# A change to a kernel

A Trainium2 kernel in Tile. Each change is traced through the code before it is run; then its result is given, and at the end why.

## The inputs

From the reference program:

~~~python
D_MODEL = 2048
BATCH = 1
SEQ = 256
DEPTH = 2
DEC_BATCH = 8
DEC_SEQ = 4
PAST_LEN = 2048
PAGE_SIZE = 128
N_META = 16
CONV_K = 4
CHUNK = 64
MIX_W = D_MODEL
GROUP_W = MIX_W // 4
N_HEADS_GRP = 4
HEAD_V = GROUP_W // N_HEADS_GRP
DN_DK = HEAD_V
GLA_DK = HEAD_V // 2
RET_DK = HEAD_V // 2
GLA_RANK = 16
GLA_TAU = 16
LRU_BLOCKS = N_HEADS_GRP
LRU_C = 8
ROPE_BASE = 10000.0
EPS = 1e-6
DN_QKV_W = 3 * N_HEADS_GRP * DN_DK
IN_SIZES = (DN_QKV_W, N_HEADS_GRP, N_HEADS_GRP, GROUP_W,
            N_HEADS_GRP * GLA_DK, N_HEADS_GRP * GLA_DK, GROUP_W, GLA_RANK,
            N_HEADS_GRP * RET_DK, N_HEADS_GRP * RET_DK, GROUP_W, MIX_W)
IN_W = sum(IN_SIZES)
kernel_name = 'hymba_delta_lru_gla_retention_step'
~~~

The reference program's inputs, by name, type and shape:

~~~text
x_prompt: float32 [1, 256, 2048]
x_sample: float32 [8, 4, 2048]
state_delta: float32 [2, 8, 4, 128, 128]
state_delta_conv: float32 [2, 8, 3, 1536]
state_lru: float32 [2, 8, 512]
state_lru_conv: float32 [2, 8, 3, 512]
state_gla: float32 [2, 8, 4, 64, 128]
state_ret: float32 [2, 8, 4, 64, 128]
meta_tokens: float32 [16, 2048]
norm_w: float32 [2, 2048]
w_in: float32 [2, 2048, 6168]
conv_a: float32 [2, 4, 1536]
a_log: float32 [2, 4]
dt_bias: float32 [2, 4]
norm_a: float32 [2, 128]
conv_b: float32 [2, 4, 512]
conv_b_bias: float32 [2, 512]
lru_wa: float32 [2, 4, 128, 128]
lru_ba: float32 [2, 512]
lru_wx: float32 [2, 4, 128, 128]
lru_bx: float32 [2, 512]
lru_lambda: float32 [2, 512]
gla_w2: float32 [2, 16, 256]
gla_b2: float32 [2, 256]
norm_c: float32 [2, 128]
w_out: float32 [2, 2048, 2048]
final_norm: float32 [2048]
~~~

## The kernel

This version passes the check below. Parts that the changes do not touch are left out, as marked.

~~~python
import math
from contextlib import ExitStack
import numpy as np
import concourse.bass as bass
import concourse.tile as tile
from concourse import mybir
from concourse._compat import with_exitstack
F32 = mybir.dt.float32
F32R = mybir.dt.float32r
U8 = mybir.dt.uint8
AF = mybir.ActivationFunctionType
ALU = mybir.AluOpType
PSUM = bass.MemoryType.PSUM
DRAM = bass.MemoryType.DRAM
L = 2
T = 304
TP = 272
KT = 16
NM = 16
NIN = 49
CH = [(0, 128), (128, 128), (256, 48)]
LEVELS = [64, 32, 16, 8, 4, 2, 1]
LN = {64: 256, 32: 256, 16: 256, 8: 272, 4: 272, 2: 304, 1: 304}
MLEV = [16, 8, 4, 2, 1]
def tile_order():
    o = [("small", 0)]
    def mat(m):
        for p in range(2):
            o.extend([(m + "q", p), (m + "k", p), (m + "v", 2 * p), (m + "v", 2 * p + 1)])
    for p in range(2):
        for h in (2 * p, 2 * p + 1):
            o += [("conv", 4 + h), ("conv", h), ("conv", 8 + h)]
        if p == 0:
            o += [("conv", 12 + n) for n in range(4)]
            mat("g")
    mat("r")
    o += [("gate", i) for i in GATES]
    return o
KU = 4
HB = 4
RB = 4
NH = KT // KU
NW = 18
NN = 18
NS9 = 5
KEEP = 6
LATE = 19
RETIRE = 32
BACKLOG = 1.5
QUEUE = 3.5
MARGIN = 0.25
SLACK = 0.4
SLICED = ("levm", "cst", "par", "bufs", "cvo", "o", "xs")
BIG = ("xh", "xl", "xf")
FT = 4
SPARE = 6
GATES = [4, 5, 6, 7, 0, 1, 8, 9, 10, 11, 12, 13, 14, 15, 2, 3]
ORDER = tile_order()
def columns(kind, i):
    if kind == "conv":
        return (128 * i if i < 12 else 1544 + 128 * (i - 12)), 128
    base = {"gq": 2056, "gk": 2312, "gv": 2568, "rq": 3096, "rk": 3352, "rv": 3608, "gate": 4120}[kind]
    return base + 128 * i, 128
PC = {}
_n = 0
# ... lines 66 to 71 left out
NPAR = _n + 16
CC = {}
# ... lines 74 to 78 left out
NCST = _n
def seq_of(c, j):
    if c < 2:
        return 0, j
    return (0, j) if j < 16 else (1 + (j - 16) // 4, (j - 16) % 4)
def slot(u, j):
    if j < 16:
        return 32 * (j // 4) + 16 * u + 8 + j % 4
    b, t = (j - 16) // 4, (j - 16) % 4
    return 32 * (b % 4) + 16 * u + 4 * (b // 4) + t
def constants():
    f = np.float32
    c = np.zeros((128, NCST), f)
    def put(name, a):
        c[:, CC[name]:CC[name] + a.shape[1]] = a
    put("id", np.eye(128, dtype=f))
    mask = np.full((128, T), -1e30, f)
    diag = np.zeros((128, T), f)
    lev = np.zeros((128, len(MLEV), T), f)
    lg = np.log(f(1.0) - f(2.0) ** (f(-5.0) - np.arange(4, dtype=f))).astype(f)
    D = np.zeros((128, 4, T), f)
    FS = np.zeros((128, 2, T), f)
    TS = np.zeros((128, 3, 4), f)
    rm = np.ones((128, T), f)
    for ci, (c0, n) in enumerate(CH):
        for j in range(n):
            sj, pj = seq_of(ci, j)
            if pj == 0:
                rm[:, c0 + j] = 0
            slen = 128 if ci < 2 else (16 if sj == 0 else 4)
            diag[j, c0 + j] = 1
            for h in range(4):
                TS[j, ci, h] = f(0.125) * np.exp(f(lg[h] * f(slen - 1 - pj)))
                FS[64 * (h % 2):64 * (h % 2) + 64, h // 2, c0 + j] = np.exp(f(lg[h] * f(pj + 1)))
            for i in range(j, n):
                si, pi = seq_of(ci, i)
                if si != sj:
                    continue
                mask[j, c0 + i] = 0
                for h in range(4):
                    D[j, h, c0 + i] = f(0.125) * np.exp(f(lg[h] * f(pi - pj)))
                for k, s in enumerate(MLEV):
                    if pi // (2 * s) == pj // (2 * s) and pj % (2 * s) < s <= pi % (2 * s):
                        lev[j, k, c0 + i] = 1
    put("mask", mask)
    put("diag", diag)
    put("rm", rm)
    TS[64:96, 2] = TS[96:128, 2] = TS[16:48, 2]
    put("TS", TS.reshape(128, -1))
    m8 = np.zeros((128, 8), f)
    for j in range(32):
        m8[[16 + j, 64 + j, 96 + j], j // 4] = 1
    put("m8", m8)
    so, st = np.zeros((128, 96), f), np.zeros((128, 128), f)
    for j in range(48):
        for u in range(2):
            so[slot(u, j), 48 * u + j] = 1
        st[j, slot(0, j)] = 1
    put("so", so)
    sm = np.zeros((128, 96), f)
    for g in range(4):
        for dst, src, n in ((0, 0, 4), (32, 4, 4), (64, 8, 16)):
# ... lines 141 to 144 left out
    pos = np.concatenate([np.arange(TP), np.tile(2048 + np.arange(4), 8)]).astype(f)
# ... lines 146 to 149 left out
    ret = np.stack([np.concatenate([rot, FS[:, p], D[:, 2 * p], D[:, 2 * p + 1]], 1) for p in range(2)])
    dec = np.zeros((128, 2, 3), f)
    for h in range(4):
        for k, n in enumerate((128, 16, 4)):
            dec[64 * (h % 2):64 * (h % 2) + 64, h // 2, k] = np.exp(f(lg[h] * f(n)))
    put("dec", dec.reshape(128, -1))
    sg = np.zeros((128, 1), f)
    sg[0:4] = 1
    sg[32:36] = -1
    put("sgn", sg)
    return c, lev, ret
LOG = []
class Clocks:
    def __init__(self):
        self.t = dict.fromkeys("PAVGSD", 0.0)
        self.wrote, self.read, self.slot = {}, {}, {}
        self.ready = 0.0
        self.last = ""
    @property
    def pe(self):
        return self.t["P"]
    def key(self, ap):
        n = ap.tensor.name
        n = self.slot.get(n, n)
        if n.split("_")[0] in BIG:
            return n, ap.offset % (KT * T) // T
        return (n, ap.offset) if n.split("_")[0] in SLICED else n
    def seen(self, table, k, kind="-"):
        end, by = table.get(k, (0.0, kind))
        return end if by == kind else end + 0.1
    def free(self, ap):
        k = self.key(ap)
        return max(self.seen(self.wrote, k), self.seen(self.read, k))
    def settled(self, ap):
        return self.seen(self.wrote, self.key(ap)) + SLACK <= self.pe
    def op(self, kind, cost, outs, ins):
        outs, ins = [self.key(x) for x in outs], [self.key(x) for x in ins]
        own = kind if kind != "S" else ""
        start = max([self.t[kind]] + [self.seen(self.wrote, k, own) for k in ins] +
                    [self.seen(self.wrote, k, kind) for k in outs if kind != "S" or self.wrote.get(k, "  ")[1] != "S"] +
                    [self.seen(self.read, k, own) for k in outs])
        if kind == "P" and cost < 0.2 and outs[0][:4] == "main" and self.last != "main":
            cost += 0.06
        if kind == "P":
            self.last = outs[0][:4]
        if kind == "S":
            self.t["S"] = start + 0.48
            self.t["D"] = max(self.t["D"], start + 1.13) + cost
            end = self.t["D"] + 0.9
        else:
            self.t[kind] = end = start + cost
        for k in ins:
            if self.read.get(k, (0.0, ""))[0] < end:
                self.read[k] = end, kind
        for k in outs:
            self.wrote[k] = end, kind
        self.ready = max(self.ready, end + MARGIN)
        LOG.append((kind,start,end,outs))
def size(ap):
    n = 1
    for s in ap.shape[1:]:
        n *= s
    return n
def price(kind, name, n, ap, cols):
    if kind == "P":
        rate = 0.0009 if name == "transpose" else 0.00167 if cols is None else 0.000425
        return max(0.05, n * rate) * (0.3 if ap.shape[0] == 32 else 1)
# ... lines 217 to 226 left out
    if name == "tensor_scalar":
        return 0.2 + 0.0034 * n
    return min(0.14 + 0.00216 * n, 0.33 + 0.0015 * n)
class Engine:
    def __init__(self, real, kind, clocks):
        self.real, self.kind, self.clocks = real, kind, clocks
    def __getattr__(self, name):
        f = getattr(self.real, name)
        def call(*a, **k):
            r = f(*a, **k)
            aps = [x for x in a if hasattr(x, "tensor")]
            out = k["out"] if "out" in k else aps.pop(0)
            ins = aps + [v for q, v in k.items() if q != "out" and hasattr(v, "tensor")]
            cols = None if self.kind == "P" else sum(size(x) == 1 for x in ins)
            if self.kind == "P" and ins[0].dtype == F32R:
                cols = 1
            self.clocks.op(self.kind, price(self.kind, name, size(out), out, cols), [out], ins)
            return r
        return call
class Threads:
    def __init__(self, clocks):
        self.live, self.clocks = [], clocks
    def add(self, g, first=False):
        t = [g, self.clocks.ready]
        self.live.insert(0, t) if first else self.live.append(t)
    def poll(self, slack=BACKLOG):
        c = self.clocks
        for t in list(self.live):
            if t[1] > c.pe or max(c.t["A"], c.t["V"]) > c.pe + slack:
                continue
            c.ready = 0.0
            try:
                next(t[0])
                t[1] = c.ready
            except StopIteration:
                self.live.remove(t)
    def idle(self):
        self.clocks.t["P"] += 0.2
        self.poll()
@with_exitstack
def trunk(ctx: ExitStack, tc: tile.TileContext, I, O):
    nc = tc.nc
    clk = Clocks()
    pe, act, dve, pool, sp = (Engine(e, k, clk) for e, k in ((nc.tensor, "P"), (nc.scalar, "A"), (nc.vector, "V"),
                                                             (nc.gpsimd, "G"), (nc.sync, "S")))
    mul, add, sub = ALU.mult, ALU.add, ALU.subtract
    table = [None]
    SETS = {AF.Exp: ("natural_log_exp_and_others",), AF.Ln: ("natural_log_exp_and_others",),
            AF.Silu: ("silu_and_others",), AF.Sigmoid: ("sigmoid_and_others",),
            AF.Tanh: ("sigmoid_and_others", "silu_and_others")}
    def tables(func):
        want = SETS.get(func)
        if want and table[0] not in want:
            nc.scalar.preload_act_table_set(want[0])
            clk.t["A"] += 1.3
            table[0] = want[0]
    def activ(out, in_, func, **kw):
        tables(func)
        act.activation(out, in_, func, **kw)
    def store(out, in_):
        r = clk.ready
        sp.dma_start(out=out, in_=in_)
        clk.ready = r
    def put(out, in_):
        r = clk.ready
        while clk.t["S"] > clk.pe + QUEUE:
            clk.ready = 0.0
            yield
        clk.ready = max(clk.ready, r)
        store(out, in_)
    def settled(*bs):
        while not all(clk.settled(b) for b in bs):
            yield
    one = ctx.enter_context(tc.tile_pool(name="one", bufs=1))
    wp = ctx.enter_context(tc.tile_pool(name="wp", bufs=3))
    two = ctx.enter_context(tc.tile_pool(name="two", bufs=2))
    pm = ctx.enter_context(tc.tile_pool(name="pm", bufs=2, space=PSUM))
    pb = ctx.enter_context(tc.tile_pool(name="pb", bufs=3, space=PSUM))
    dr = ctx.enter_context(tc.tile_pool(name="dr", bufs=1, space=DRAM))
    ctx.enter_context(tc.manual_schedule())
    cst = one.tile([128, NCST], F32, name="cst")
    par = one.tile([128, NPAR], F32, name="par")
    levm = one.tile([128, len(MLEV), T], U8, name="levm")
    ones = one.tile([128, 128], F32, name="ones")
    eps = one.tile([128, 4], F32, name="eps")
    def C(name, a=0, n=1):
        return cst[:, CC[name] + a:CC[name] + a + n]
    def PA(name, l, a=0, n=1):
        k = PC[name, l] if (name, l) in PC else PC[name]
        return par[:, k + a:k + a + n]
    ident = C("id", 0, 128)
    xh = one.tile([128, KT, T], F32R, name="xh", tag="xh")
    xl = one.tile([128, KT, T], F32R, name="xl")
    rstd = one.tile([128, T], F32, name="rstd")
    ssq = one.tile([128, T], F32, name="ssq")
    bufs = one.tile([128, 16, 24], F32, name="bufs")
    cvo = one.tile([128, 16, 27], F32, name="cvo")
    lst = one.tile([128, L, 4, 8], F32, name="lst")
    lso = one.tile([128, 4, 9], F32, name="lso")
    w2 = one.tile([128, L, 256], F32, name="w2")
    col = one.tile([128, 4, 3, 4], F32, name="col")
    rowt = one.tile([128, T], F32, name="rowt")
    coef = one.tile([128, 1], F32, name="coef")
    nlam = one.tile([128, 8], F32, name="nlam")
    glP = [one.tile([128, T], F32, name=f"glP{p}") for p in range(2)]
    zpad = [one.tile([128, 384], F32, name=f"z{i}") for i in range(2)]
    lx = {k: one.tile([128, 384], F32, name=f"lx{k}") for k in "de"}
    ktb = one.tile([16, 128], F32, name="ktb")
    els = one.tile([128, 12], F32, name="els")
    o_dram = dr.tile([128, KT, T], F32, name="o_dram")
    xs_dram = dr.tile([128, KT, T], F32, name="xs_dram")
    scr_rows = [dr.tile([8, T], F32, name=f"rows{l}") for l in range(L)]
    tags = {}
    def fixed(tag, shape, dtype=F32):
        t = one.tile(shape, dtype, name=tag, tag=tag)
        tags[t.tensor.name] = clk.slot[t.tensor.name] = tag
        return t
    def recast(b, dtype):
        t = fixed(tags.pop(b.tensor.name), list(b.shape), dtype)
        if b.tensor.name in lent:
            lent[t.tensor.name] = lent.pop(b.tensor.name)
        return t
    def place(i, dtype):
        return fixed(f"m{i}", [128, T], dtype)
    xin = [place(i, F32) for i in range(KT)]
    sqs = [place(KT + i, F32) for i in range(6)]
    mh, ml = {}, {}
    wides = [[0.0, one.tile([128, 384], F32, name=f"g{i}")] for i in range(NW)]
    narrows = [[0.0, fixed(f"n{i}", [128, T])] for i in range(NN)]
    spare, lent = [], {}
    S9s = [[0.0, fixed(f"s9.{i}", [128, 9, 128])] for i in range(NS9)]
    at = {"e": 0}
    def lend(old):
        spare.clear()
        lent.clear()
        for i in range(2 * KT):
            b = place(i, F32)
            lent[b.tensor.name] = i // 2
            spare.append([max([clk.pe] + [clk.free(t) for t in old]), b])
    def ripe(q):
        return [x for x in q if x[0] <= clk.pe]
    def choose(wide):
        w = ripe(wides)
        if wide:
            return wides, w
        m = [x for x in ripe(spare) if lent[x[1].tensor.name] >= at["e"] - RETIRE]
        n = ripe(narrows)
        if m and (at["e"] < LATE or not n):
            return spare, sorted(m, key=lambda x: -lent[x[1].tensor.name])
        return (narrows, n) if n else (wides, w if len(w) > KEEP else [])
    def take(n=1, wide=False):
        r = []
        while len(r) < n:
            q, c = choose(wide)
            if c:
                q.remove(c[0])
                r.append(c[0][1])
            else:
                yield
        return r if n > 1 else r[0]
    def take_now(wide=False):
        for _ in range(600):
            q, c = choose(wide)
            if c:
                q.remove(c[0])
                return c[0][1]
            bg.idle()
        raise RuntimeError("no buffer")
    def give(*bs):
        for b in bs:
            q = spare if b.tensor.name in lent else wides if b.shape[1] == 384 else narrows
            q.append([clk.free(b), b])
    def claim(kt):
        i = GATES.index(kt)
        bs = [x for x in ripe(spare) if lent[x[1].tensor.name] == i]
        if len(bs) < 2:
            return False
        for x in bs:
            spare.remove(x)
        mh[kt], ml[kt] = place(2 * i, F32R), place(2 * i + 1, F32R)
        return True
    def take9():
        while not ripe(S9s):
            yield
        x = min(ripe(S9s), key=lambda x: x[0])
        S9s.remove(x)
        return x[1]
    def give9(*bs):
        S9s.extend([clk.free(b), b] for b in bs)
    turn = {}
    def spin(t, tag, n):
        turn[tag] = (turn.get(tag, -1) + 1) % n
        clk.slot[t.tensor.name] = f"{tag}{turn[tag]}"
        return t
    def pt(tag):
        return spin(pb.tile([128, 512], F32, tag=tag, name=tag), tag, 3)
    def pmain():
        return spin(pm.tile([128, 512], F32, tag="main", name="main"), "main", 2)
    units = []
    for l in range(L):
        for ph, n in (("in", NIN), ("out", KT)):
            units += [(l, ph, e, q) for e in range(n) for q in range(NH) if ph == "out" or e or q == 0]
    units[:FT * NH + 1] = [(0, "in", e, q) for q in range(NH) for e in range(1, FT + 1)] + units[:1]
    raws, wholes, his, los = {}, {}, {}, {}
    def load(u):
        if u >= len(units):
            return
        l, ph, e, q = units[u]
        raws[u] = spin(wp.tile([128, KU, 128], F32, tag="raw", name="raw", bufs=RB), "raw", RB)
        if ph == "in" and e == 0:
            store(raws[u], I["w_small"][l])
        else:
            store(raws[u], (I["w_in"][l, e - 1] if ph == "in" else I["w_out"][l, e])[:, KU * q:KU * q + KU, :])
    def split(u):
        if u >= len(units):
            return
        r = raws.pop(u)
        if units[u][1] == "in" and units[u][2] == 0:
            his[u] = los[u] = r
            return
        his[u] = spin(wp.tile([128, KU, 128], F32R, tag="hi", name="hi", bufs=HB), "hi", HB)
        los[u] = spin(wp.tile([128, KU, 128], F32R, tag="lo", name="lo", bufs=HB), "lo", HB)
        activ(his[u], r, AF.Copy)
        wholes[u] = r
    def low(u):
        if u in wholes:
            dve.tensor_sub(los[u], wholes.pop(u), his[u].bitcast(F32))
    bg = Threads(clk)
    got = {}
    def need(*keys):
        while not all(k in got and (not hasattr(got[k], "tensor") or clk.settled(got[k])) for k in keys):
            yield
    def x_piece(l, kt, x):
        x_split(l, kt, x)
        squares(kt, x)
    def x_split(l, kt, x):
        nw = PA("nw", l, kt)
        activ(xh[:, kt, :], x, AF.Copy, scale=nw)
        dve.scalar_tensor_tensor(xl[:, kt, :], x, nw, xh[:, kt, :].bitcast(F32), op0=mul, op1=sub)
    def squares(kt, x, sq=None, last=False):
        a = ssq[:, T - x.shape[-1]:]
        if kt == 0:
            activ(a, x, AF.Square)
        else:
            if sq is None:
                sq = spin(two.tile([128, T], F32, tag="sq", name="sq"), "sq", 2)
            sq = sq[:, T - x.shape[-1]:]
            activ(sq, x, AF.Square)
            if last:
                return sq
            pool.tensor_add(a, a, sq)
    def finish_rstd(c0=0, more=None):
        ps = pt("e")
        r = rstd[:, c0:]
        pe.matmul(ps[:, c0:T], ones, ssq[:, c0:], start=True, stop=more is None)
        if more is not None:
            pe.matmul(ps[:, c0:T], ones, more, start=False, stop=True)
        activ(r, ps[:, c0:T], AF.Ln, scale=1.0 / 2048, bias=eps[:, 0:1])
        activ(r, r, AF.Exp, scale=-0.5)
    def seqs(t):
        return t[:, 275:331].rearrange("p (b s) -> p b s", s=7)
    def fours(t):
        return t[:, TP:T].rearrange("p (b s) -> p b s", s=4)
    def evac_conv(l, i, ps):
        ct = spin(two.tile([128, 332], F32, tag="ct", name="ct", bufs=3), "ct", 3)
        out = take_now()
        sv = seqs(ct)
        pool.memset(ct[:, 0:3], 0.0)
        pool.tensor_copy(out=sv[:, :, 0:3], in_=bufs[:, i, :].rearrange("p (b s) -> p b s", s=3))
        dve.tensor_mul(ct[:, 3:275], ps[:, 0:TP], rstd[:, 0:TP])
        dve.tensor_mul(sv[:, :, 3:7], fours(ps), fours(rstd))
        pool.tensor_copy(out=cvo[:, i, 0:3], in_=ct[:, 272:275])
        pool.tensor_copy(out=cvo[:, i, 3:27].rearrange("p (b s) -> p b s", s=3), in_=sv[:, :, 4:7])
        bg.add(conv_taps(l, i, ct, out), first=True)
    def conv_taps(l, i, ct, out):
        yield
        sv = seqs(ct)
        acc = spin(two.tile([128, 332], F32, tag="acc", name="acc"), "acc", 2)
        if i < 12:
            w = lambda j: PA("cva", l, 4 * i + j)
            activ(acc[:, 0:328], ct[:, 0:328], AF.Copy, scale=w(0))
        else:
            w = lambda j: PA("cvb", l, 4 * (i - 12) + j)
            activ(acc[:, 0:328], ct[:, 0:328], AF.Identity, scale=w(0), bias=PA("cbb", l, i - 12))
        yield
        for j in (1, 2):
            dve.scalar_tensor_tensor(acc[:, 0:328], ct[:, j:j + 328], w(j), acc[:, 0:328], op0=mul, op1=add)
        dve.scalar_tensor_tensor(out[:, 0:TP], ct[:, 3:275], w(3), acc[:, 0:TP], op0=mul, op1=add)
        dve.scalar_tensor_tensor(fours(out), sv[:, :, 3:7], w(3), seqs(acc)[:, :, 0:4], op0=mul, op1=add)
        yield
        got["conv", l, i] = out
    def evac_plain(key, ps, scale=None, c0=0):
        t = take_now(key[0] in ("gk", "rk"))
        if scale is None:
            dve.tensor_mul(t[:, c0:T], ps[:, c0:T], rstd[:, c0:])
        else:
            dve.scalar_tensor_tensor(t[:, :T], ps[:, :T], scale, rstd, op0=mul, op1=mul)
        got[key] = t
    def rows_thread(l):
        yield from need(("small", l))
        zz = got.pop(("small", l))
        a, b = yield from take(2)
        z = yield from take()
        ps = pt("e")
# ... lines 531 to 534 left out
        R = slice(0, 64)
# ... lines 536 to 547 left out
        dve.tensor_scalar(a[R, :T], a[R, :T], coef[R, 0:1], None, op0=mul)
        dve.tensor_tensor_scan(rowt[0:4, :], C("rm", 0, T)[0:4], a[0:4, :T], 0.0, op0=mul, op1=add)
        yield
        v = fours(rowt[0:4])
        dve.tensor_sub(b[0:4, 0:32].rearrange("p (b s) -> p b s", s=4),
                       v[:, :, 3:4].to_broadcast([4, 8, 4]), v)
        activ(rowt[32:36, :], a[32:36, :T], AF.Copy)
        for c0, n in ((0, 128), (128, 128), (256, 16)):
            activ(rowt[64:68, c0:c0 + n], rowt[0:4, c0:c0 + n], AF.Identity, scale=-1.0,
                  bias=rowt[0:4, c0 + n - 1:c0 + n])
        yield
        activ(rowt[64:68, TP:T], b[0:4, 0:32], AF.Copy)
        yield
        yield from put(scr_rows[l][0:4, :], rowt[0:4, :])
        yield from put(scr_rows[l][4:8, :], rowt[32:36, :])
        yield
        ps = pt("e")
        for c, (c0, n) in enumerate(CH):
            pe.transpose(ps[:n, 128 * c:128 * c + 96], rowt[0:96, c0:c0 + n], ident[0:96, 0:96])
        for c, (c0, n) in enumerate(CH):
            q = lambda k: ps[:n, 128 * c + 32 * k:128 * c + 32 * k + 4]
            activ(col[:n, 0, c, :], q(0), AF.Copy, scale=-1.0)
            activ(col[:n, 1, c, :], q(1), AF.Copy)
            activ(col[:n, 3, c, :], q(2), AF.Exp)
        for g in (64, 96):
            pe.matmul(ps[g:g + 32, 320:324], rowt[0:96, TP:T], ident[0:96, 64:68], start=True, stop=True)
        activ(col[64:128, 3, 2, :], ps[64:128, 320:324], AF.Exp)
        yield
        dve.tensor_sub(col[:, 2], col[:, 1], col[:, 0])
        activ(col[:, 1], col[:, 1], AF.Exp)
        yield
        activ(col[:, 2], col[:, 2], AF.Exp)
        yield
        dve.tensor_scalar(col[:, 2], col[:, 2], -1.0, None, op0=mul)
        got["rows", l] = 1
        ps = [pt("e"), pt("e")]
        for p in range(2):
            pe.matmul(ps[p][:, :T], w2[64:80, l, 128 * p:128 * p + 128], z[64:80, :T], start=True, stop=True)
        for p, t in ((0, a), (1, b)):
            gb = PA("glb", l, p)
            dve.tensor_scalar(glP[p], ps[p][:, :T], gb, 0.0, op0=add, op1=ALU.min)
            activ(t[:, :T], ps[p][:, :T], AF.Abs, bias=gb)
            activ(t[:, :T], t[:, :T], AF.Exp, scale=-1.0)
            activ(t[:, :T], t[:, :T], AF.Ln, bias=1.0)
            yield
        for p, t in ((0, a), (1, b)):
            dve.tensor_sub(t[:, :T], t[:, :T], glP[p])
            dve.tensor_tensor_scan(glP[p], C("rm", 0, T), t[:, :T], 0.0, op0=mul, op1=add)
        give(z, a, b)
        yield
        got["glP", l] = 1
    def stash(l, kt, o):
        if at["e"] > RETIRE and o.tensor.name not in lent and len(ripe(narrows)) >= SPARE:
            got["o", l, kt] = o
        else:
            yield from put(o_dram[:, kt, :], o[:, :T])
            give(o)
            got["o", l, kt] = None
    def spots(x, u, rows, src):
        x = x[rows].rearrange("p (j g w) -> p j g w", j=3, g=4)
        src = src[rows, 256:304].rearrange("p (j g t) -> p j g t", j=3, g=4)
        for j, c in ((0, 8), (1, 0), (2, 4)):
            pool.tensor_copy(out=x[:, j, :, 16 * u + c:16 * u + c + 4], in_=src[:, j])
    def reads(tag, x, S9):
        ps = pt(tag)
        for j in (1, 2, 0):
            for g in range(4):
                pe.matmul(ps[32 * g:32 * g + 32, 0:128], x[:, 128 * j + 32 * g:128 * j + 32 * g + 32],
                          S9[:, 4 * j - 3 + g if j else 0, :], start=j == 1, stop=j == 0)
        return ps[:, 0:128]
    def thrice(out, x, rows):
        if rows == 48:
            pe.matmul(out[32:64], x[:, TP:T], ident, start=True, stop=True)
        pe.transpose(out[0:rows], x[:, 256:256 + rows], ident)
        for g in (64, 96):
            pe.matmul(out[g:g + 32], x[:, TP:T], ident, start=True, stop=True)
    def low_part(out, x, lo, scale=None):
        r = slice(lo, lo + 32)
        if scale is None:
            dve.tensor_sub(out[r], x[r], out[r].bitcast(F32))
        else:
            dve.scalar_tensor_tensor(out[r], x[r], scale[r], out[r].bitcast(F32), op0=mul, op1=sub)
    def spread(vm, R, b0, n):
        pool.tensor_mul(vm, R[:, None, 128:256].bitcast(F32).to_broadcast([128, n, 128]),
                        C("m8", b0, n)[:, :, None].to_broadcast([128, n, 128]))
    def advance(tag, S9, p0, n, products):
        ps = pt(tag)
        for i, (out, k, v) in enumerate(products):
            pe.matmul(ps[out, :128 * n], k, v, start=i == 0 or out.start > 0,
                      stop=i + 1 == len(products) or products[i + 1][0].start > 0)
        dve.tensor_add(S9[:, p0:p0 + n, :], S9[:, p0:p0 + n, :],
                       ps[:, :128 * n].rearrange("p (b v) -> p b v", v=128))
    def o_norm(tag, l, kt, ot, sq, wcol, scale, bias, lnscale):
        ps = pt(tag)
        pe.matmul(ps[:, :T], ones, sq[:, :T], start=True, stop=True)
        activ(sq[:, :T], ps[:, :T], AF.Ln, scale=scale, bias=bias)
        activ(sq[:, :T], sq[:, :T], AF.Exp, scale=-0.5, bias=lnscale)
        yield
        if wcol is None:
            dve.tensor_mul(ot[:, :T], ot[:, :T], sq[:, :T])
        else:
            dve.scalar_tensor_tensor(ot[:, :T], ot[:, :T], wcol, sq[:, :T], op0=mul, op1=mul)
        yield from settled(ot)
        yield from stash(l, kt, ot)
    LNC = math.log(128.0 ** -0.5)
    def delta_thread(l, p, tag):
        hs = (2 * p, 2 * p + 1)
        yield from need(("rows", l))
        dk = dr.tile([2, 128, 320], F32, tag="dk", name="dk", bufs=4)
        dx = dr.tile([20, 1024], F32, tag="dx", name="dx", bufs=4)
        K, Q, V, KN, VB, KTL, Eb, AT, qe, egl = ({} for _ in range(10))
        yield from need(*[("conv", l, k + h) for h in hs for k in (0, 4, 8)])
        GB = yield from take(2)
        BB = yield from take(2, True)
# ... lines 662 to 669 left out
        KN = dict(enumerate((yield from take(2, True))))
# ... lines 671 to 690 left out
        for h in range(2):
# ... lines 692 to 703 left out
            egl[h] = one.tile([128, 11], F32, tag=f"egl{p}{h}", name="egl")
# ... lines 705 to 716 left out
        BM = BB
# ... lines 718 to 731 left out
        for _ in range(3):
# ... lines 733 to 764 left out
        XB = yield from take(1, True)
# ... lines 766 to 775 left out
        UF = dict(enumerate((yield from take(2, True))))
        MS = yield from take(1, True)
# ... lines 778 to 841 left out
        ps = pt(tag)
# ... lines 843 to 847 left out
        ps = pt(tag)
# ... lines 849 to 853 left out
        ps = pt(tag)
# ... lines 855 to 860 left out
        ps = pt(tag)
# ... lines 862 to 866 left out
        ps = pt(tag)
# ... lines 868 to 872 left out
        LQ, SL, R = {}, {}, {}
# ... lines 874 to 878 left out
        ps = pt(tag)
# ... lines 880 to 1009 left out
    def pair_thread(l, p, m, tag):
# ... lines 1011 to 1030 left out
        Q, K = got.pop((m + "q", l, p)), got.pop((m + "k", l, p))
        V = [got.pop((m + "v", l, 2 * p + h)) for h in range(2)]
# ... lines 1033 to 1035 left out
        kt = (yield from take()) if m == "g" else None
        AT = yield from take(2)
        VT = yield from take(2, True)
        if m == "g":
            P_ = glP[p]
# ... lines 1041 to 1080 left out
        else:
            D = yield from take()
            E = yield from take()
            stage = {}
            def prep(k, part):
# ... lines 1086 to 1088 left out
                Z, d = zpad[k % 2], (D, E)[k % 2]
                vw = lambda t: t[:, :n].rearrange("p (b u s) -> p b u s", u=2, s=s)
                if part == 0:
                    ref = vw(P_)[:, :, 0, s - 1:s].to_broadcast([128, nb, s])
# ... lines 1093 to 1099 left out
            def gram(k):
                s = LEVELS[k]
                n = LN[s]
                Z = zpad[k % 2]
                psh = [pt(tag), pt(tag)]
                rh = [slice(0, 64), slice(64, 128)]
                if s == 64:
                    for c in range(2):
                        for h in range(2):
                            b = 128 * c
                            pe.matmul(psh[h][0:64, b + 64:b + 128], Z[rh[h], b:b + 64], Z[rh[h], b + 64:b + 128],
                                      start=True, stop=True)
                    v = lambda t: t[0:64, 0:256].rearrange("p (c i) -> p c i", c=2)[:, :, 64:128]
                    for h in range(2):
                        activ(v(AT[h]), v(psh[h]), AF.Copy)
                elif s == 32:
                    for a in (0, 64):
                        for c in range(2):
                            for h in range(2):
                                b = 128 * c + a
                                pe.matmul(psh[h][a:a + 32, b + 32:b + 64], Z[rh[h], b:b + 32], Z[rh[h], b + 32:b + 64],
                                          start=True, stop=True)
                    for a in (0, 64):
                        v = lambda t: t[a:a + 32, 0:256].rearrange("p (c i) -> p c i", c=2)[:, :, a + 32:a + 64]
                        for h in range(2):
                            activ(v(AT[h]), v(psh[h]), AF.Copy)
                else:
                    for c0 in range(0, n, 128):
                        w = min(128, n - c0)
                        for h in range(2):
                            pe.matmul(psh[h][:, c0:c0 + w], Z[rh[h], c0:c0 + 128], Z[rh[h], c0:c0 + w],
                                      start=True, stop=True)
                    for h in range(2):
                        dve.copy_predicated(AT[h][:, :n], levm[:, MLEV.index(s), :n], psh[h][:, :n])
            for step in range(len(LEVELS) + 3):
                if step >= 3:
                    gram(step - 3)
                for part in (2, 1, 0):
                    if 0 <= step - part < len(LEVELS):
                        prep(step - part, part)
                yield
            give(D, E)
            pool.tensor_mul(K[:, :T], K[:, :T], kt[:, :T])
            yield
        KTL = yield from take()
        R = yield from take(2)
        R = [recast(x, F32R) for x in R]
        ps, ps2 = pt(tag), pt(tag)
        for c in range(2):
            pe.transpose(ps[:, 128 * c:128 * c + 128], K[:, 128 * c:128 * c + 128], ident)
        thrice(ps[:, 256:384], K, 64)
        for h in range(2):
# ... lines 1152 to 1155 left out
        for h in range(2):
            own, other = slice(64 * h, 64 * h + 64), slice(64 - 64 * h, 128 - 64 * h)
            pk = ps[:, 256 + 64 * h:320 + 64 * h]
            sc = C("TS", 8 + 2 * p + h) if m == "r" else None
            if m == "r":
                for c in range(2):
                    b = 128 * c + 64 * h
                    activ(KTL[:, b:b + 64], ps[:, b:b + 64], AF.Copy, scale=C("TS", 4 * c + 2 * p + h))
            activ(R[h][:, own], pk, AF.Copy, scale=1.0 if sc is None else sc)
            pool.tensor_scalar(R[h][:, other], ident[:, 0:64], 0.0, None, op0=mul)
            activ(ktb[:, own], pk[0:16], AF.Copy, scale=1.0 if sc is None else sc[0:16])
            activ(R[h][:, 128:256], ps2[:, 128 * h:128 * h + 128], AF.Copy)
            lows += [(R[h][:, own], pk, 64, sc), (R[h][:, 128:256], ps2[:, 128 * h:128 * h + 128], 96)]
        for h in range(2):
            spots(lx["e"], h, slice(64 * h, 64 * h + 64), qe)
        give(*V, K, Q)
        if m == "g":
            give(kt)
        SS = yield from take()
# ... lines 1175 to 1177 left out
        ps = pt(tag)
# ... lines 1179 to 1233 left out
    def skip(l):
        return NM if l == L - 1 else 0
    def gate_thread(l):
        c0 = skip(l)
        for k0 in range(0, KT, 2):
            ks = GATES[k0:k0 + 2]
            for kt in ks:
                while at["e"] < RETIRE or not claim(kt):
                    yield
            os_ = {}
            for kt in ks:
                yield from need(("o", l, kt))
                os_[kt] = got.pop(("o", l, kt))
                if os_[kt] is None:
                    os_[kt] = yield from take()
                    yield from settled(o_dram[:, kt, :])
                    yield from put(os_[kt][:, :T], o_dram[:, kt, :])
            yield from need(*[("gate", l, kt) for kt in ks])
            gs = {kt: got.pop(("gate", l, kt)) for kt in ks}
            for kt in ks:
                activ(gs[kt][:, c0:T], gs[kt][:, c0:T], AF.Silu)
            yield from settled(*os_.values(), *gs.values())
            for kt in ks:
                pool.tensor_mul(gs[kt][:, c0:T], gs[kt][:, c0:T], os_[kt][:, c0:T])
            yield
            for kt in ks:
                activ(mh[kt][:, c0:], gs[kt][:, c0:T], AF.Copy)
            yield
            for kt in ks:
                dve.tensor_sub(ml[kt][:, c0:], gs[kt][:, c0:T], mh[kt][:, c0:].bitcast(F32))
                give(gs[kt], os_[kt])
                got["m", l, kt] = 1
    def level_masks():
        yield from need(("conv", 0, 5))
        for k in range(len(MLEV)):
            b = yield from take()
            yield from put(b[:, :T], I["lev"][:, k, :])
            yield from settled(b)
            pool.tensor_copy(out=levm[:, k, :], in_=b[:, :T])
            give(b)
            yield
    def mixers(l):
        if l:
            lend([*mh.values(), *ml.values()])
        def chain():
            yield from rows_thread(l)
            for m in "gr":
                for p in range(2):
                    yield from pair_thread(l, p, m, "e")
        def deltas():
            for p in range(2):
                yield from delta_thread(l, p, "d")
        bg.add(gate_thread(l))
        bg.add(deltas())
        bg.add(chain())
        bg.add(lru_thread(l, "e"))
    nc.scalar.preload_act_table_set("silu_and_others")
    table[0] = "silu_and_others"
    def load_x(k, n):
        for j in range(k, k + n):
            store(xin[j], I["x"][:, j, :])
    load_x(0, 1)
    store(par, I["par"])
    load(0)
    load_x(1, 1)
    load_x(2, 2)
    for u in range(1, RB):
        load(u)
    load_x(KU, KU)
    for t, v in ((ones, 1.0), (eps[:, 0:1], 1e-6), (eps[:, 1:2], 1e-12),
                 (eps[:, 2:3], LNC), (eps[:, 3:4], 1e-37), (rowt, 0.0), (col, 0.0),
                 (lx["d"], 0.0), (lx["e"], 0.0), (zpad[0], 0.0), (zpad[1], 0.0)):
        pool.memset(t, v)
    for kt in range(KU):
        x_split(0, kt, xin[kt])
        if kt < HB - 1:
            split(kt)
            if kt < HB - 2:
                low(kt)
                load(kt + RB)
    for kt in range(KU):
        squares(kt, xin[kt], sqs[kt % 6])
    def begin(u):
        kt = KU + u
        if kt < KT:
            x_split(0, kt, xin[kt])
        low(u + HB - 2)
        split(u + HB - 1)
        load(u + HB - 2 + RB)
        if kt < KT:
            squares(kt, xin[kt], sqs[kt % 6])
        if u % KU == 0 and u < 2 * KU:
            load_x(2 * KU + u, KU)
        if u == 5:
            store(cst, I["cst"])
            store(bufs, I["bufs"][0])
            store(lst, I["s_lru"])
            store(w2[64:80], I["w2"])
        if kt == KT:
            lend(xin + sqs)
            bg.add(level_masks())
    ys, xres, main, normed, xf = [], {}, {}, set(), None
    def evac_out(l, e, ps, xf):
        xb = xres.pop(e)
        xr = xb[:, skip(l):T]
        dve.tensor_add(xr, ps[:, skip(l):T], xr)
        if l == 0:
            store(xs_dram[:, e, :], xr)
            x_piece(1, e, xr)
            give(xb)
        else:
            ys.append(squares(e, xr, last=e == KT - 1))
            dve.tensor_scalar(xf[:, e, NM:], xr, PA("fn", 0, e), None, op0=mul)
            give(xb)
    for u, (l, ph, e, q) in enumerate(units):
        if u <= KT - KU:
            begin(u)
        else:
            low(u + HB - 2)
            split(u + HB - 1)
            load(u + HB - 2 + RB)
        if ph == "in" and q == 0:
            if u == 0 or units[u - 1][0] < l:
                mixers(l)
            at["e"] = e
        if ph == "out" and q == 0:
            at["e"] = NIN
            if e == KT // 2:
                tables(AF.Ln)
            if e == 0 and l == L - 1:
                xf = one.tile([128, KT, T], F32, name="xf", tag="xh")
            if e == 0:
                while not all(("m", l, k) in got for k in range(KT)):
                    bg.idle()
            for k in ((0, 1) if e == 0 else (e + 1,)):
# ... lines 1369 to 1376 left out
        c0 = skip(l) if ph == "out" or ORDER[e][0] == "gate" else 0
# ... lines 1378 to 1423 left out
OUTS = {"y": (128, KT, T - NM), "p_delta": (L, 4, 128, 128), "s_delta": (L, 4, 128, 8, 128),
# ... lines 1425 to 1435 left out
    for e, (kind, k) in enumerate(ORDER):
# ... lines 1437 to 1447 left out
    def put(name, l, a):
        k = PC[name, l] if (name, l) in PC else PC[name]
        p[:a.shape[0], k:k + a.shape[1]] = a
# ... lines 1451 to 1479 left out
def unpack(r):
    y = r["y"].transpose(2, 1, 0).reshape(288, 2048)
    cv = r["cv"].reshape(L, 128, 16, 9, 3).transpose(0, 3, 4, 2, 1).reshape(L, 9, 3, 2048)
    lru = r["lru"].transpose(0, 3, 2, 1).reshape(L, 9, 512)
    mat = lambda a: a.reshape(L, 4, -1, 8, 128).transpose(0, 3, 1, 2, 4)
    pm = lambda a: a.reshape(L, 1, 4, -1, 128)
    out = (y[None, 0:256], y[256:].reshape(8, 4, 2048),
           pm(r["p_delta"]), cv[:, 0:1, :, :1536], lru[:, 0:1], cv[:, 0:1, :, 1536:], pm(r["p_gla"]), pm(r["p_ret"]),
           mat(r["s_delta"]), cv[:, 1:, :, :1536], lru[:, 1:], cv[:, 1:, :, 1536:], mat(r["s_gla"]), mat(r["s_ret"]))
    return tuple(np.ascontiguousarray(a) for a in out)
def kernel(**inputs):
# ... lines 1491 to 1495 left out
    I = {k: nc.dram_tensor(f"in_{k}_dram", v.shape, mybir.dt.from_np(v.dtype), kind="ExternalInput").ap()
         for k, v in packed.items()}
    O = {k: nc.dram_tensor(f"out_{k}_dram", s, F32, kind="ExternalOutput").ap() for k, s in OUTS.items()}
# ... lines 1499 to 1503 left out
~~~

## The check

Each version is built for the chip and then run in the instruction-level simulator with its race detector on. The run must end, and the outputs must be finite and agree with the reference within bounds. A version can fail by a data race, a semaphore race, a deadlock, NaN or inf, wrong values, a read of memory that it has not written, or a refusal by the build. The simulator fills memory that was never written with NaN and refuses most reads of bytes that still belong to an earlier tile. Tile gives a tile its slot at its first write; tiles of one tag take their slots in the order in which the code first writes them, while other ready work may be reordered; a deadlock over slots is found when the kernel is built.

## Change 1, to the kernel above

~~~diff
--- before.py
+++ after.py
@@ -53,6 +53,9 @@
 SLICED = ("levm", "cst", "par", "bufs", "cvo", "o", "xs")
 BIG = ("xh", "xl", "xf")
 FT = 4
+PARTS = (slice(0, 1), slice(1, KU))
+WARM = 10
+CSTU = 8
 SPARE = 6
 GATES = [4, 5, 6, 7, 0, 1, 8, 9, 10, 11, 12, 13, 14, 15, 2, 3]
 ORDER = tile_order()
@@ -94,7 +97,7 @@
     put("id", np.eye(128, dtype=f))
     mask = np.full((128, T), -1e30, f)
     diag = np.zeros((128, T), f)
-    lev = np.zeros((128, len(MLEV), T), f)
+    lev = np.zeros((128, len(MLEV), 88), f)
     lg = np.log(f(1.0) - f(2.0) ** (f(-5.0) - np.arange(4, dtype=f))).astype(f)
     D = np.zeros((128, 4, T), f)
     FS = np.zeros((128, 2, T), f)
@@ -119,7 +122,7 @@
                     D[j, h, c0 + i] = f(0.125) * np.exp(f(lg[h] * f(pi - pj)))
                 for k, s in enumerate(MLEV):
                     if pi // (2 * s) == pj // (2 * s) and pj % (2 * s) < s <= pi % (2 * s):
-                        lev[j, k, c0 + i] = 1
+                        lev[j, k, 32 * ci + i % 64 // (2 * s) * s + i % s] = 1
     put("mask", mask)
     put("diag", diag)
     put("rm", rm)
@@ -158,7 +161,6 @@
     sg[32:36] = -1
     put("sgn", sg)
     return c, lev, ret
-LOG = []
 class Clocks:
     def __init__(self):
         self.t = dict.fromkeys("PAVGSD", 0.0)
@@ -184,7 +186,7 @@
         return self.seen(self.wrote, self.key(ap)) + SLACK <= self.pe
     def op(self, kind, cost, outs, ins):
         outs, ins = [self.key(x) for x in outs], [self.key(x) for x in ins]
-        own = kind if kind != "S" else ""
+        own = kind if kind not in "SG" else ""
         start = max([self.t[kind]] + [self.seen(self.wrote, k, own) for k in ins] +
                     [self.seen(self.wrote, k, kind) for k in outs if kind != "S" or self.wrote.get(k, "  ")[1] != "S"] +
                     [self.seen(self.read, k, own) for k in outs])
@@ -204,7 +206,6 @@
         for k in outs:
             self.wrote[k] = end, kind
         self.ready = max(self.ready, end + MARGIN)
-        LOG.append((kind,start,end,outs))
 def size(ap):
     n = 1
     for s in ap.shape[1:]:
@@ -306,7 +307,7 @@
     ctx.enter_context(tc.manual_schedule())
     cst = one.tile([128, NCST], F32, name="cst")
     par = one.tile([128, NPAR], F32, name="par")
-    levm = one.tile([128, len(MLEV), T], U8, name="levm")
+    levm = one.tile([128, len(MLEV), 88], U8, name="levm")
     ones = one.tile([128, 128], F32, name="ones")
     eps = one.tile([128, 4], F32, name="eps")
     def C(name, a=0, n=1):
@@ -428,10 +429,16 @@
             units += [(l, ph, e, q) for e in range(n) for q in range(NH) if ph == "out" or e or q == 0]
     units[:FT * NH + 1] = [(0, "in", e, q) for q in range(NH) for e in range(1, FT + 1)] + units[:1]
     raws, wholes, his, los = {}, {}, {}, {}
-    def load(u):
+    def load(u, to=KU):
         if u >= len(units):
             return
         l, ph, e, q = units[u]
+        if u == 0:
+            if u not in raws:
+                raws[u] = spin(wp.tile([128, KU, 128], F32, tag="raw", name="raw", bufs=RB), "raw", RB)
+            k = 0 if to < KU else 1
+            store(raws[u][:, k:to, :], I["w_in"][l, e - 1][:, k:to, :])
+            return
         raws[u] = spin(wp.tile([128, KU, 128], F32, tag="raw", name="raw", bufs=RB), "raw", RB)
         if ph == "in" and e == 0:
             store(raws[u], I["w_small"][l])
@@ -446,11 +453,14 @@
             return
         his[u] = spin(wp.tile([128, KU, 128], F32R, tag="hi", name="hi", bufs=HB), "hi", HB)
         los[u] = spin(wp.tile([128, KU, 128], F32R, tag="lo", name="lo", bufs=HB), "lo", HB)
-        activ(his[u], r, AF.Copy)
+        for ks in PARTS if u == 0 else (slice(0, KU),):
+            activ(his[u][:, ks], r[:, ks], AF.Copy)
         wholes[u] = r
     def low(u):
         if u in wholes:
-            dve.tensor_sub(los[u], wholes.pop(u), his[u].bitcast(F32))
+            r = wholes.pop(u)
+            for ks in PARTS if u == 0 else (slice(0, KU),):
+                dve.tensor_sub(los[u][:, ks], r[:, ks], his[u][:, ks].bitcast(F32))
     bg = Threads(clk)
     got = {}
     def need(*keys):
@@ -564,13 +574,13 @@
         ps = pt("e")
         for c, (c0, n) in enumerate(CH):
             pe.transpose(ps[:n, 128 * c:128 * c + 96], rowt[0:96, c0:c0 + n], ident[0:96, 0:96])
+        for g in (64, 96):
+            pe.matmul(ps[g:g + 32, 320:324], rowt[0:96, TP:T], ident[0:96, 64:68], start=True, stop=True)
         for c, (c0, n) in enumerate(CH):
             q = lambda k: ps[:n, 128 * c + 32 * k:128 * c + 32 * k + 4]
             activ(col[:n, 0, c, :], q(0), AF.Copy, scale=-1.0)
             activ(col[:n, 1, c, :], q(1), AF.Copy)
             activ(col[:n, 3, c, :], q(2), AF.Exp)
-        for g in (64, 96):
-            pe.matmul(ps[g:g + 32, 320:324], rowt[0:96, TP:T], ident[0:96, 64:68], start=True, stop=True)
         activ(col[64:128, 3, 2, :], ps[64:128, 320:324], AF.Exp)
         yield
         dve.tensor_sub(col[:, 2], col[:, 1], col[:, 0])
@@ -1124,13 +1134,25 @@
                         for h in range(2):
                             activ(v(AT[h]), v(psh[h]), AF.Copy)
                 else:
+                    late = lambda t: t.rearrange("p (k u s) -> p k u s", u=2, s=s)[:, :, 1, :]
                     for c0 in range(0, n, 128):
-                        w = min(128, n - c0)
-                        for h in range(2):
-                            pe.matmul(psh[h][:, c0:c0 + w], Z[rh[h], c0:c0 + 128], Z[rh[h], c0:c0 + w],
-                                      start=True, stop=True)
+                        for b in (0, 64) if c0 < 256 else (0,):
+                            w = min(64, n - c0)
+                            for h in range(2):
+                                o = psh[h][b:b + 64, c0 // 4:c0 // 4 + w // 2].rearrange("p (k s) -> p k s", s=s)
+                                pe.matmul(o, Z[rh[h], c0 + b:c0 + b + 64], late(Z[rh[h], c0 + b:c0 + b + w]),
+                                          start=True, stop=True)
                     for h in range(2):
-                        dve.copy_predicated(AT[h][:, :n], levm[:, MLEV.index(s), :n], psh[h][:, :n])
+                        for b, c0, w, nc_ in ((0, 0, 64, 2), (64, 0, 64, 2), (0, 256, n - 256, 1)):
+                            if w == 0:
+                                continue
+                            r = slice(b, b + 64)
+                            q = lambda t: t[:, c0 // 4:c0 // 4 + nc_ * w // 2].rearrange(
+                                "p (c k s) -> p c k s", c=nc_, s=s)
+                            o = AT[h][r, c0:c0 + 128 * nc_] if nc_ == 2 else AT[h][r, c0:c0 + w]
+                            o = o.rearrange("p (c x) -> p c x", c=nc_)[:, :, b:b + w]
+                            o = o.rearrange("p c (k u s) -> p c k u s", u=2, s=s)[:, :, :, 1, :]
+                            dve.copy_predicated(o, q(levm[r, MLEV.index(s), :]), q(psh[h][r, :]))
             for step in range(len(LEVELS) + 3):
                 if step >= 3:
                     gram(step - 3)
@@ -1267,9 +1289,9 @@
         yield from need(("conv", 0, 5))
         for k in range(len(MLEV)):
             b = yield from take()
-            yield from put(b[:, :T], I["lev"][:, k, :])
+            yield from put(b[:, :88], I["lev"][:, k, :])
             yield from settled(b)
-            pool.tensor_copy(out=levm[:, k, :], in_=b[:, :T])
+            pool.tensor_copy(out=levm[:, k, :], in_=b[:, :88])
             give(b)
             yield
     def mixers(l):
@@ -1294,16 +1316,20 @@
             store(xin[j], I["x"][:, j, :])
     load_x(0, 1)
     store(par, I["par"])
-    load(0)
+    load(0, 1)
     load_x(1, 1)
+    load(0, KU)
     load_x(2, 2)
     for u in range(1, RB):
         load(u)
-    load_x(KU, KU)
+    load_x(KU, 2 * KU)
     for t, v in ((ones, 1.0), (eps[:, 0:1], 1e-6), (eps[:, 1:2], 1e-12),
                  (eps[:, 2:3], LNC), (eps[:, 3:4], 1e-37), (rowt, 0.0), (col, 0.0),
                  (lx["d"], 0.0), (lx["e"], 0.0), (zpad[0], 0.0), (zpad[1], 0.0)):
         pool.memset(t, v)
+    warm = pt("e")
+    for _ in range(WARM):
+        pe.matmul(warm[:, :128], ones, ones, start=True, stop=True)
     for kt in range(KU):
         x_split(0, kt, xin[kt])
         if kt < HB - 1:
@@ -1322,9 +1348,9 @@
         load(u + HB - 2 + RB)
         if kt < KT:
             squares(kt, xin[kt], sqs[kt % 6])
-        if u % KU == 0 and u < 2 * KU:
-            load_x(2 * KU + u, KU)
-        if u == 5:
+        if u == 0:
+            load_x(3 * KU, KU)
+        if u == CSTU:
             store(cst, I["cst"])
             store(bufs, I["bufs"][0])
             store(lst, I["s_lru"])
~~~

### Trace

1. The hunks, in order.
 - PARTS, WARM=10 and CSTU=8 are new.
 - `lev` and `levm` shrink from T to 88 columns, with a compact column index.
 - LOG is removed, and `own` becomes "" for kind "G" in the clock model.
 - `load(0)` is cut into two DMAs; `split` and `low` of unit 0 run in two slices.
 - In `rows_thread` the two extra matmuls move ahead of the `col` reads.
 - `gram` for s<=16 uses 64-row blocks, late columns only, and a four-dimensional `copy_predicated`.
 - `level_masks` moves 88 columns.
 - The x loads come earlier, ten warm-up matmuls go to a `pt("e")` tile, and the cst/bufs/lst/w2 loads move from u=5 to u=8.

2. Does the compact mask lose or merge entries? The index is `32 * ci + i % 64 // (2 * s) * s + i % s`. For ci<2 the condition keeps i and j in one 2s block, and 2s<=32, so both lie in the same half of 64. Row j therefore fixes the half, and 32 columns per chunk suffice. For s=16, i=112 gives i%64=48, 48//32*16=16, plus 0: column 16. The late view of half 64 has k=1 at offset 48, which is column 16. They match.

3. Chunk 2 has i<48, and decode sequences start at 16+4b. For s=2, i=18 has pi=2; 18//4*2+18%2=8, so column 72. The late view gives k=4, element 0, which is 8. For s=16 nothing in chunk 2 is masked. The largest column is 64+23=87, inside 88.

4. `gram` by hand. At s=16, n=256: c0=0 and 128, b=0 and 64, w=64. The outputs are `psh[h][b:b+64, 0:32]` and `32:64`, seen as [64,2,16]; `late(Z[...])` is [64,2,16]. At s=8 or 4, c0=256 gives w=16, columns 64:72. At s=1, w=48 gives columns 64:88, [64,24,1]. Output and moving shapes agree each time. The stationary slice at 256 ends at 320, inside the 384 columns that `pool.memset` clears at the start through `zpad[0]` and `zpad[1]`. The body of `prep` is partly left out, but this is a subset of the earlier 256:384 read.

5. Could the 64-row matmuls conflict in PSUM? `psh` is two tiles, one per h, so row group 0-63 writes one bank and 64-127 the other; different row tiles never share a bank. Within a bank the two b values are different column tiles on separate quadrants. Each matmul has start=True; as the Trainium skill's PSUM page states, that clears only bits, not data, and nothing accumulates afterwards. Earlier columns survive.

6. Is every column read by `copy_predicated` written? For (0,0,64,2), `q` takes columns 0:64 of rows 0:64, which c0=0 and 128 filled; rows 64:128 likewise. For chunk 2, columns 64:64+w//2 of rows 0:64 were filled by M=64. At s=16, `n - 256` is 0 and `continue` skips it. No unwritten PSUM is touched.

7. Shapes and operand rules. For s=1 the output is AT[r, 0:256] as [64,2,128], cut to [64,2,64], then [64,2,32,1]; mask and data are [64,2,32,1]. For chunk 2, c=1, b=0, giving [64,1,w/2s,s]. That is three free dimensions, and a Vector operand of three-dimensional patterns holds that, partitions being separate. Mask, data and output all start at partition 0 or 64. Data is the only PSUM input and the mask the only SBUF tensor input, so the two-SBUF-inputs quadrant hazard does not arise.

8. Which AT entries changed before and are not reached now? Masked entries satisfy pi%(2s)>=s, and sequence starts are multiples of 2s wherever a mask bit exists, so all are late columns of the same half. The set of written entries is identical. The fill of AT sits in left-out lines and is unchanged.

9. `level_masks`: the DMA writes b[:, :88], the copy reads b[:, :88], and `I` takes its shape from the packed array. The thread starts at u=12 after `lend` and waits for conv 5 (e=4), while `gram` needs the g tiles much later in ORDER. No direct key links the two; the distance in emission is large. The clock key of `levm[r]` at partition 64 differs from the written one, but that table only models time; Tile's own tracking orders the accesses.

10. `load(0, 1)` creates the raw tile and writes 0:1; `load(0, KU)` finds it in `raws` and writes 1:4. Together these are all four slices, both before `split(0)` pops it. units[0] is (0,"in",1,0), so `w_in[0, 0]` with q=0 is the right source. `his[0]` and `los[0]` are written over 0:1 and 1:4 in full, and `low(0)` is emitted before `load(4)` reuses the raw slot.

11. X loads: 0, 1, 2-3, then `load_x(KU, 2 * KU)` gives 4-11, and u=0 gives 12-15. All sixteen arrive once; `x_split` of 12 happens at u=8. The destinations have separate tags. CSTU: `bufs` first matters after unit 12 completes tile e=1, and `small`, which starts rows, is unit 16; u=8 precedes both. The body of `lru_thread` is partly left out.

12. Warm-up: `ones` is memset earlier in the text, and the tile is one of three "e" banks; 3+3+2 makes eight banks. Ten start=True writes by one engine land in issue order, nobody reads them, and the slot frees after the last matmul.

13. Moved row matmuls: they write partitions 64-127, columns 320:324. Chunk 2's transpose covers partitions 0-47 of columns 256:352; chunks 0 and 1 use columns below 224. No bytes overlap, and the only reader of 64:128 at 320:324 still follows.

14. The clock change merely adds 0.1 of modelled delay for Pool; it shifts emission, and buffer waits poll. SBUF use falls. No fault was found. The riskiest access is the compact `copy_predicated` on rows 64:128, closed by `[:, :, b:b + 64]` matching the index formula. The residual risk is a builder rule on the multi-dimensional operands or a changed emission order. The forecast is a pass.

Verdict before the run: it passes the check (chance of passing: 86 in 100).

### Result

The version deadlocked.

~~~text
DeadlockException: Deadlock detected!
Tile ct_646 (needed by I-647, InstMemset from kernel.py::237) is waiting for a slot of tag 'ct' (without tag= or offset=, a tile's tag is its name) of pool 'two' (bufs=3); all of that tag's slots are held by ct_575, ct_597, ct_621.
Tile raw_657 (needed by I-658, InstDMACopy from kernel.py::237) is waiting for a slot of tag 'raw' (without tag= or offset=, a tile's tag is its name) of pool 'wp' (bufs=4); all of that tag's slots are held by raw_524, raw_583, raw_607, raw_632.
If the tiles on a line above must be live at the same time, raise bufs= for their tag or give some of them another tag.
  line 1525, in kernel: with tile.TileContext(nc) as tc:
~~~

## Trying a fix

ct_646, needed by the memset I-647, is a fourth `ct`; ct_575, ct_597 and ct_621 still hold the three slots. Units 12 to 15 finish four conv tiles in succession, and each `ct` is freed only by its `conv_taps`. CSTU=8 puts cst after `load(14)`, so raw 15 queues behind it, and `split(15)` runs at u=12. The modelled ScalarE clock then likely passes `c.pe + slack`, so `poll` skips the taps. The fourth evacuation's `tensor_mul` then precedes on VectorE the taps that free its slot: a cycle. raw_657, likely unit 22, waits for raw_524, likely unit 18, whose `low` follows on VectorE. A repair can bound unfinished taps whatever the clock says. Two also fits `acc`, whose pool has two buffers; restoring u=5 would only move the timing.

~~~diff
--- before.py
+++ after.py
@@ -498,5 +498,9 @@
     def fours(t):
         return t[:, TP:T].rearrange("p (b s) -> p b s", s=4)
+    taps = []
     def evac_conv(l, i, ps):
+        while len(taps) >= 2:
+            bg.idle()
+        taps.append((l, i))
         ct = spin(two.tile([128, 332], F32, tag="ct", name="ct", bufs=3), "ct", 3)
         out = take_now()
@@ -524,4 +528,5 @@
         dve.scalar_tensor_tensor(out[:, 0:TP], ct[:, 3:275], w(3), acc[:, 0:TP], op0=mul, op1=add)
         dve.scalar_tensor_tensor(fours(out), sv[:, :, 3:7], w(3), seqs(acc)[:, :, 0:4], op0=mul, op1=add)
+        taps.remove((l, i))
         yield
         got["conv", l, i] = out
~~~

Before a new `ct` is taken, at most one earlier `conv_taps` is unfinished, so a slot's last reader is already emitted and no cycle over `ct` or `acc` remains. `bg.idle` advances the modelled clock until the taps, first in the list, may run. No tile is added. The risk is that idling also emits other threads at new points, where another tag's slot order, in left-out lines, could close a second cycle. A pass is more likely. Chance of passing: 77 in 100.

The patched version passed the check.

The pass confirms that bounding unfinished taps removes the deadlock. It does not show which line set it off: CSTU=8 was not run alone, and the gate rests partly on left-out lines. Nor does it show which test in `poll` held the taps back, `t[1] > c.pe` or the one with `slack`. The patch removes the fault, which arises in the build; the patched version was not run on a chip. By count, `len(taps) >= 3` would bound `ct` too; two was chosen for `acc`. `rows_thread` takes two `pt("e")` tiles together and reads the second only after a `yield`, without such a guard.

## Why change 1 failed

A tile of a full tag gets its slot only when an older one is released, and Tile releases a tile after all its accesses. The accesses that end a `ct` sit in a background generator, whose first step is an empty `yield`. `spin` only notes a slot for the clock model and does not wait for it, so before the change only the modelled times in `poll` protected these lines; no printed line bounded the unissued taps.

On a chip. The build stops while the instructions are being ordered, so no program exists and nothing reaches a chip.

The trace in hindsight. Step 14 went wrong where it said that "it shifts emission, and buffer waits poll". `take` and `take_now` do wait until a buffer is ripe, but `pt`, `raw` and `ct` go through `spin`, which never waits. Emission order is therefore part of correctness here.

No step visited `evac_conv`. Step 11 did note that unit 12 completes tile e=1, yet did not go on to the next three units and the `bufs=3` of `ct`. It also weighed u=8 only by who reads the moved data first, and not by the raw loads that queue behind it and move the modelled clocks.

Step 12's warm-up was weighed for its operand, its PSUM slots and the order of its writes only; its matmuls also advance `clk.pe`, which enters the poll gate. Step 9 relied on emission distance alone for `levm`, which is no ordering proof, although this failure does not touch it. The mask arithmetic of steps 2 to 7 is not contradicted: the patched version keeps it and passes.

To carry over. When a change alters the cost model, or the loads and other work that it times, and that model decides when background generators issue their instructions, check each fixed-slot tag whose readers sit in such a generator: count the tiles that can be opened before the first one's last reader is issued, compare the count with `bufs`, and look for a guard in code. Where modelled time is the only guard, the order has to be settled again by a build of the changed version.
